# A change to a kernel

A Trainium2 kernel in Tile for eight cores. Each change is traced through the code before it is run; then its result is given, and at the end why.

## The inputs

From the reference program:

~~~python
D_MODEL = 2048
BATCH = 1
SEQ = 256
DEPTH = 1
CHUNK = 64
N_MIXERS = 2
EPS = 1e-6
GLA_HEADS = 4
GLA_KEY_WIDTH = D_MODEL // 2
GLA_VAL_WIDTH = D_MODEL
GLA_DK = GLA_KEY_WIDTH // GLA_HEADS
GLA_DV = GLA_VAL_WIDTH // GLA_HEADS
GLA_GATE_RANK = 16
GLA_GATE_TEMP = 16.0
GLA_IN_WIDTH = 2 * GLA_KEY_WIDTH + 2 * GLA_VAL_WIDTH + GLA_GATE_RANK
S5_WIDTH = D_MODEL // 2
S5_GROUP = 16
S5_GROUPS = S5_WIDTH // S5_GROUP
S5_STATE = 64
S5_DT_MIN = 1e-3
S5_DT_MAX = 1e-1
S5_EIG_CLIP = -1e-4
MLP_HIDDEN = 4 * D_MODEL
kernel_name = "hybrid_gla_s5_stream_block"
~~~

The reference program's inputs, by name, type and shape, before any split over the cores:

~~~text
x: bfloat16 [1, 256, 2048]
gla_norm: bfloat16 [1, 2048]
gla_w_in: bfloat16 [1, 2048, 6160]
gla_w_gate_up: bfloat16 [1, 16, 1024]
gla_b_gate: bfloat16 [1, 1024]
gla_o_norm: bfloat16 [1, 512]
gla_w_out: bfloat16 [1, 2048, 2048]
s5_norm: bfloat16 [0, 2048]
s5_w_in: bfloat16 [0, 2048, 1024]
s5_lam_re: bfloat16 [0, 64, 64]
s5_lam_im: bfloat16 [0, 64, 64]
s5_log_dt: bfloat16 [0, 64]
s5_b_re: bfloat16 [0, 64, 64, 16]
s5_b_im: bfloat16 [0, 64, 64, 16]
s5_c_re: bfloat16 [0, 64, 16, 64]
s5_c_im: bfloat16 [0, 64, 16, 64]
s5_d: bfloat16 [0, 1024]
s5_w_out: bfloat16 [0, 1024, 4096]
mlp_norm: bfloat16 [1, 2048]
mlp_w_up: bfloat16 [1, 2048, 8192]
mlp_w_down: bfloat16 [1, 8192, 2048]
final_norm: bfloat16 [2048]
~~~

## The kernel

This version passes the check below.

~~~python
import concourse.bass as bass
from concourse import mybir
from concourse.kernels.custom_comms.operand import DstId, remote_transfer
from concourse.replica_groups import PhysicalAddress, get_dma_mask_from_physical, logical_to_physical_core_id
BF = mybir.dt.bfloat16
F32 = mybir.dt.float32
AF = mybir.ActivationFunctionType
ALU = mybir.AluOpType
ET = mybir.EngineType
EIGHT = ("core_a", "core_b", "hbm")
HEAD = ("core_a", "core_b")
EPS = 1e-6
LN16 = 2.772588722239781
D = 2048
NP = 4
W = 256 // NP
def input_shard_spec():
    return {
        "gla_w_gate_up": (None, None, HEAD),
        "gla_b_gate": (None, HEAD),
        "gla_o_norm": (None, "hbm"),
        "gla_w_out": (None, None, EIGHT),
        "mlp_norm": (None, EIGHT),
        "mlp_w_up": (None, None, EIGHT),
        "mlp_w_down": (None, EIGHT, None),
        "final_norm": (EIGHT,),
    }
def kernel(tc, ins, outs):
    nc = tc.nc
    G = [list(range(8))]
    PE, V, A, P, SP = nc.tensor, nc.vector, nc.scalar, nc.gpsimd, nc.sync
    with tc.sbuf_pool(name="sb", bufs=1) as sb, tc.psum_pool(name="ps", bufs=8) as ps:
        def tile(shape, dt, name, bufs=None):
            if bufs is None:
                return sb.tile(shape, dt, name=name)
            return sb.tile(shape, dt, name=name, tag=name.rstrip("0123456789_"), bufs=bufs)
        def bank(name):
            return ps.tile([128, 512], F32, name=name, tag="bank")
        def behind(inst, gate):
            if gate is not None:
                tc.add_manual_dep(
                    inst.ins, gate.ins.name,
                    mybir.DependencyInfo(mybir.DependencyClass.Sync, mybir.DependencyReason.DATA), reason="gate",
                )
        every_z = [tile([128, 8, 129], F32, f"every_z{t}") for t in range(2)]
        every_h = [tile([128, 8, 129], F32, f"every_h{t}") for t in range(2)]
        recv = [[tile([128, 8, W], BF, f"recv{t}_{n}") for n in range(NP)] for t in range(2)]
        peer = [tile([128, 256], BF, f"peer{t}") for t in range(2)]
        every_f = [tile([128, 8, 132], F32, f"every_f{t}") for t in range(2)]
        flat = peer + every_z + every_h + every_f + recv[0] + recv[1]
        with tc.collective(
            replica_groups=G, shared_outs=[x[:] for x in flat], sems=10 + 2 * NP
        ) as cc, tc.manual_schedule():
            sems = list(cc.sems)
            def gather(dst, src, pattern):
                s = sems.pop()
                inc = cc.remote_dma_broadcast_einops(dst[:], src, remote_sem=s, repeat=pattern)
                cc.wait_inc(s, inc, acquire=[dst[:]])
            def scatter(dst, src, pattern):
                s = sems.pop()
                inc = cc.remote_dma_broadcast_einops(dst[:], src, remote_sem=s, rearrange=pattern)
                cc.wait_inc(s, inc, acquire=[dst[:]])
            x_sb = [tile([128, D], BF, f"big{t}", 2) for t in range(2)]
            ws = tile([128, 16, 256], BF, "ws")
            wg = tile([128, 16, 16], BF, "wg")
            wv = tile([128, 16, 256], BF, "wv")
            wr = tile([128, 16, 256], BF, "wr")
            wo = tile([128, 16, 256], BF, "wo")
            wu = tile([128, 16, 1024], BF, "wu")
            wd = tile([128, 8, 2048], BF, "wd")
            gvec = tile([16, 128], BF, "gvec")
            vecs = tile([4, 128], BF, "vecs")
            wgu = tile([17, 256], BF, "wgu")
            fin = tile([128, 256], BF, "fin")
            x = ins["x"]
            A.dma_start(out=gvec[:], in_=ins["gla_norm"][0, :].rearrange("(k p) -> k p", p=128))
            A.preload_act_table_set("natural_log_exp_and_others")
            A.dma_start(out=wgu[0:16, :], in_=ins["gla_w_gate_up"][0])
            A.dma_start(out=wgu[16:17, :], in_=ins["gla_b_gate"][:, :])
            A.dma_start(out=vecs[0:2, :], in_=ins["mlp_norm"][0, :].rearrange("(k p) -> k p", p=128))
            A.dma_start(out=vecs[2:4, :], in_=ins["gla_o_norm"][0, :].rearrange("(k p) -> k p", p=128))
            for i in range(2):
                cs = slice(1024 * i, 1024 * i + 1024)
                SP.dma_start(out=x_sb[0][:, cs], in_=x[0, 0:128, cs])
            win = ins["gla_w_in"][0].rearrange("(k p) c -> p k c", p=128)
            SP.dma_start(out=wg[:], in_=win[:, :, 6144:6160])
            SP.dma_start(out=x_sb[1][:], in_=x[0, 128:256, :])
            pid = SP.partition_id()
            soff = SP.snap((pid // 2) * 256 + ((pid % 2) * (-1024) + 1024))
            voff = SP.snap(pid * 256)
            def load_win(w, off, halves=(0, 1), gate=None):
                for i in halves:
                    ks = slice(8 * i, 8 * i + 8)
                    behind(SP.dma_start(out=w[:, ks, :], in_=win[:, ks, bass.ds(off, 256)]), gate)
            load_win(ws, soff)
            load_win(wv, voff + 2048)
            load_win(wr, voff + 4096, (0,))
            wov = ins["gla_w_out"][0].rearrange("(k p) c -> p k c", p=128)
            def load_wo(i, gate=None):
                ks = slice(8 * i, 8 * i + 8)
                behind(SP.dma_start(out=wo[:, ks, :], in_=wov[:, ks, :]), gate)
            wuv = ins["mlp_w_up"][0].rearrange("(k p) c -> p k c", p=128)
            wdv = ins["mlp_w_down"][0].rearrange("(k p) c -> p k c", p=128)
            def load_wu(c, i, gate=None):
                ks, cs = slice(8 * i, 8 * i + 8), slice(c * 256, c * 256 + 256)
                behind(SP.dma_start(out=wu[:, ks, cs], in_=wuv[:, ks, cs]), gate)
            def load_wd(m, gate=None):
                behind(SP.dma_start(out=wd[:, m, :], in_=wdv[:, m, :]), gate)
            ident = tile([128, 128], BF, "ident")
            ones = tile([128, 512], BF, "ones")
            suf = tile([128, 128], BF, "suf")
            ind = tile([128, 2], BF, "ind")
            eps = tile([128, 1], F32, "eps")
            V.memset(ones[:], 1.0)
            pv = V.partition_id()
            odd = V.snap(pv % 2)
            even = V.snap(1 - pv % 2)
            col = V.snap(pv * 256)
            even_p = P.snap(1 - P.partition_id() % 2)
            V.memset(eps[:], EPS)
            P.affine_select(out=ident[:], in_=ones[:, 0:128], pattern=[[-1, 128]], compare_op=ALU.is_equal, fill=0.0, base=0, channel_multiplier=1)
            P.affine_select(out=suf[:], in_=ones[:, 0:128], pattern=[[-1, 128]], compare_op=ALU.is_gt, fill=0.0, base=0, channel_multiplier=1)
            P.memset(suf[64:128, 0:64], 0.0)
            P.memset(ind[:], 0.0)
            P.memset(ind[0:64, 0:1], 1.0)
            P.memset(ind[64:128, 1:2], 1.0)
            table = tile([128, 2, 2], F32, "table")
            P.memset(table[:, 0, 0:1], 1.0 / 16.0)
            P.memset(table[:, 0, 1:2], 0.0)
            P.memset(table[:, 1, 0:1], 0.0)
            P.memset(table[:, 1, 1:2], -LN16)
            sel = tile([128, 1, 2], F32, "sel")
            V.tensor_copy(sel[:], table[:, bass.ds(odd, 1), :])
            nh = [0]
            def heat(n):
                nh[0] += 1
                b = bank(f"heat{nh[0]}")
                for i in range(n):
                    PE.matmul(b[:], lhsT=ones[:, 0:128], rhs=ones[:], start=True, stop=True)
            heat(4)
            def rstd(out, ms, power=-0.5, scale=1.0, name="r"):
                l = tile([128, out.shape[1]], F32, f"ln_{name}")
                A.activation(l[:], ms, AF.Ln, bias=eps[:], scale=scale)
                return A.activation(out, l[:], AF.Exp, scale=power)
            def columns(src, n, name):
                b = bank(f"{name}p")
                bb = b[:].bitcast(BF)
                PE.transpose(bb[:, 0:n], src[:], ident[0:n, 0:n])
                o = tile([128, n], F32, name)
                V.tensor_copy(o[:], bb[:, 0:n])
                return o
            gcol = columns(gvec, 16, "gcol")
            xT = [tile([128, 16, 128], BF, f"xT{t}") for t in range(2)]
            rs1, bc = [None] * 2, [None] * 2
            tbs = {}
            def turn(t, hh):
                tb = bank(f"tp{t}{hh}")
                tbv = tb[:].bitcast(BF).rearrange("p (k q) -> p k q", k=8)
                for k in range(8):
                    kk = hh * 8 + k
                    PE.transpose(tbv[:, k, :], x_sb[t][:, kk * 128 : kk * 128 + 128], ident[:])
                tbs[t, hh] = tbv
            def evac(t, a, b):
                hh, n = a // 8, b - a
                V.tensor_tensor(
                    xT[t][:, a:b, :], tbs[t, hh][:, a - 8 * hh : b - 8 * hh, :],
                    gcol[:, a:b].unsqueeze(2).to_broadcast([128, n, 128]), ALU.mult,
                )
            msx = [tile([128, 2], F32, f"msx{t}") for t in range(2)]
            def square(t, i):
                junk = tile([128, 1024], BF, f"junk{t}{i}", 1)
                A.activation(junk[:], x_sb[t][:, 1024 * i : 1024 * i + 1024], AF.Square, scale=float(D) ** -0.5, accum_out=msx[t][:, i : i + 1])
            def stat(t):
                ms = tile([128, 1], F32, f"ms{t}")
                P.tensor_tensor(ms[:], msx[t][:, 0:1], msx[t][:, 1:2], ALU.add)
                rs1[t] = tile([128, 1], F32, f"rs1_{t}")
                rstd(rs1[t][:], ms[:], name=f"x{t}")
            dh, dl = {}, {}
            def rows1(t):
                dh[t] = tile([128, 128], BF, f"dh{t}")
                dl[t] = tile([128, 128], BF, f"dl{t}")
                V.tensor_scalar(dh[t][:], ident[:], rs1[t][:], None, ALU.mult)
                V.scalar_tensor_tensor(dl[t][:], ident[:], rs1[t][:], dh[t][:], ALU.mult, ALU.subtract)
            def rows2(t):
                b = bank(f"bc{t}")
                PE.matmul(b[:, 0:128], lhsT=ones[:, 0:128], rhs=dh[t][:], start=True, stop=False)
                PE.matmul(b[:, 0:128], lhsT=ones[:, 0:128], rhs=dl[t][:], start=False, stop=True)
                bc[t] = tile([128, 128], F32, f"bc{t}")
                A.activation(bc[t][:], b[:, 0:128], AF.Copy)
            def proj(t, w, n, name, b=None, ks=range(16)):
                b = b or bank(name)
                for k in ks:
                    PE.matmul(b[:, 0:n], lhsT=xT[t][:, k, :], rhs=w[:, k, :], start=(k == 0), stop=(k == 15))
                return b
            def projT(t, w, j, ks=range(16), b=None):
                b = b or bank(f"pr{t}{j}")
                for k in ks:
                    PE.matmul(b[:, 0:128], lhsT=w[:, k, j * 128 : j * 128 + 128], rhs=xT[t][:, k, :], start=(k == 0), stop=(k == 15))
                return b[:, 0:128]
            vS, la = [None] * 2, [None] * 2
            msgk = [tile([128, 256], BF, f"msgk{t}") for t in range(2)]
            pair_cols = [tile([128, 2, 256], BF, f"pair{t}") for t in range(2)]
            qT, dec, fac = [None] * 2, [None] * 2, [None] * 2
            glTs = [tile([17, 128], BF, f"glTs{t}") for t in range(2)]
            for t in range(2):
                P.memset(glTs[t][:], 1.0)
            def gates1(t, b=None):
                b = b or proj(t, wg, 16, f"pg{t}")
                gl = tile([128, 16], BF, f"gl{t}")
                A.activation(gl[:], b[:, 0:16], AF.Copy, scale=rs1[t][:])
                return gl
            def gates2(t, gl):
                tb = bank(f"glT{t}")
                tbb = tb[:].bitcast(BF)
                PE.transpose(tbb[0:16, 0:128], gl[:], ident[:])
                glT = glTs[t]
                V.tensor_copy(glT[0:16, :], tbb[0:16, 0:128])
                return glT
            us, es = {}, {}
            def gates3a(t, glT):
                u = bank(f"u{t}")
                PE.matmul(u[:, 0:256], lhsT=glT[:], rhs=wgu[:], start=True, stop=True)
                us[t] = u
            def gates3b(t):
                u = us[t]
                e = tile([128, 256], F32, f"e{t}")
                A.activation(e[:], u[:, 0:256], AF.Abs)
                A.activation(e[:], e[:], AF.Exp, scale=-1.0)
                A.activation(e[:], e[:], AF.Ln, bias=1.0)
                es[t] = e
            def gates3c(t):
                u, e = us[t], es[t]
                la[t] = tile([128, 256], BF, f"la{t}")
                V.scalar_tensor_tensor(la[t][:], u[:, 0:256], 0.0, e[:], ALU.min, ALU.subtract)
            def gates4(t):
                s = bank(f"s{t}")
                PE.matmul(s[:, 0:256], lhsT=suf[:], rhs=la[t][:], start=True, stop=True)
                for j in range(2):
                    PE.matmul(s[:, 256 + 2 * j : 258 + 2 * j], lhsT=la[t][:, j * 128 : j * 128 + 128], rhs=ind[:], start=True, stop=True)
                fac[t] = tile([128, 256], F32, f"fac{t}")
                A.activation(fac[t][:], s[:, 0:256], AF.Exp, scale=sel[:, 0, 0:1], bias=sel[:, 0, 1:2])
                dec[t] = tile([128, 4], F32, f"dec{t}")
                A.activation(dec[t][:], s[:, 256:260], AF.Exp, scale=1.0 / 16.0)
            def send_k(t, b):
                last = V.scalar_tensor_tensor(msgk[t][:], b[:, 0:256], rs1[t][:], fac[t][:], ALU.mult, ALU.mult)
                V.tensor_copy(pair_cols[t][:, bass.ds(odd, 1), :], msgk[t][:].unsqueeze(1))
                return last
            def swap(t):
                sem = sems.pop()
                for arm in tc.SwitchCoreId([ET.Pool], n=128):
                    here = arm.pa.phys
                    there = logical_to_physical_core_id(arm.logical ^ 1, arm.node_id_4, trn_type="TRN2")
                    pa = PhysicalAddress.from_phys(there)
                    mask = get_dma_mask_from_physical(here, there)
                    engines = [e for e in range(16) if mask >> e & 1][:8]
                    cc.remote_dma_fused([
                        remote_transfer(
                            dst_ids=[DstId(rid=pa.rid, pnc=pa.pnc)], dma_engine_mask=sum(1 << e for e in engines),
                            remote_sem=sem.sem, src=msgk[t][:], dst=peer[t][:],
                        )
                    ])
                cc.wait_inc(sem, 8, acquire=[peer[t][:]])
            def fetch(t, eng=V):
                where = even if eng is V else even_p
                eng.tensor_copy(pair_cols[t][:, bass.ds(where, 1), :], peer[t][:].unsqueeze(1))
            tbq = {}
            def turn_q(t):
                tb = bank(f"qT{t}")
                tbv = tb[:].bitcast(BF)[:, 0:256].rearrange("p (j q) -> p j q", j=2)
                for j in range(2):
                    PE.transpose(tbv[:, j, :], pair_cols[t][:, 1, j * 128 : j * 128 + 128], ident[:])
                tbq[t] = tbv
            def keep_q(t):
                qT[t] = tile([128, 2, 128], BF, f"qT{t}")
                A.activation(qT[t][:], tbq[t], AF.Copy)
            def values(t, b):
                vS[t] = tile([128, 256], BF, f"v{t}")
                return A.activation(vS[t][:], b[:, 0:256], AF.Copy, scale=rs1[t][:])
            sh, se = {}, {}
            def silu1(t, bv, j):
                h = tile([128, 128], F32, f"sh{t}{j}")
                e = tile([128, 128], F32, f"se{t}{j}")
                V.tensor_tensor(h[:], bv, bc[t][:], ALU.mult)
                V.tensor_scalar(e[:], h[:], -40.0, None, ALU.max)
                sh[t, j], se[t, j] = h, e
            def sigmoid(t, js):
                for j in js:
                    A.activation(se[t, j][:], se[t, j][:], AF.Exp, scale=-1.0)
                for j in js:
                    A.activation(se[t, j][:], se[t, j][:], AF.Ln, bias=1.0)
                for j in js:
                    A.activation(se[t, j][:], se[t, j][:], AF.Exp, scale=-1.0)
            def sig(t, j, stage):
                bias, scale = ((0.0, -1.0), (1.0, 1.0), (0.0, -1.0))[stage]
                A.activation(se[t, j][:], se[t, j][:], (AF.Exp, AF.Ln, AF.Exp)[stage], bias=bias, scale=scale)
            wz = {}
            def weigh(t, j):
                wz[t, j] = tile([128, 128], F32, f"wz{t}{j}")
                V.scalar_tensor_tensor(wz[t, j][:], sh[t, j][:], vcol[:, 2 + j : 3 + j], oTs[t][:, j, :], ALU.mult, ALU.mult)
            states = {}
            msgz, o2, oTs = [None] * 2, [None] * 2, [None] * 2
            pbs = {}
            def outer(t):
                for c in range(2):
                    rws = slice(64 * c, 64 * c + 64)
                    pb = bank(f"pb{t}{c}")
                    for j in range(2):
                        PE.matmul(pb[:, j * 256 : j * 256 + 256], lhsT=pair_cols[t][rws, 0, j * 128 : j * 128 + 128], rhs=vS[t][rws, :], start=True, stop=True)
                    pbs[t, c] = pb
            def accumulate(t, c, js=(0, 1)):
                pb = pbs[t, c]
                if (t, c) == (0, 0):
                    S = tile([128, 2, 256], BF, f"S{t}{c}")
                    A.activation(S[:], pb[:].rearrange("p (j v) -> p j v", j=2), AF.Copy)
                    states[t, c] = S
                    return
                if 0 in js:
                    states[t, c] = tile([128, 2, 256], BF, f"S{t}{c}")
                before = states[(t, c - 1) if c else (t - 1, 1)]
                for j in js:
                    V.scalar_tensor_tensor(
                        states[t, c][:, j, :], before[:, j, :], dec[t][:, 2 * j + c : 2 * j + c + 1],
                        pb[:, j * 256 : j * 256 + 256], ALU.mult, ALU.add,
                    )
            oQs = {}
            P11 = tile([128, 2, 256], BF, "P11")
            qd = tile([128, 2, 64], BF, "qd")
            def tail_terms():
                A.activation(P11[:], pbs[1, 1][:].rearrange("p (j v) -> p j v", j=2), AF.Copy)
                for j in range(2):
                    V.tensor_scalar(qd[:, j, :], qT[1][:, j, 64:128], dec[1][:, 2 * j + 1 : 2 * j + 2], None, ALU.mult)
            def gla_tail():
                for dst in (oTs[1], oQs[1]):
                    for jj in range(2):
                        terms = [(P11, j, qT[1][:, j, 64:128]) for j in range(2)] + [(states[1, 0], j, qd[:, j, :]) for j in range(2)]
                        for i, (S, j, q) in enumerate(terms):
                            PE.matmul(
                                dst[:, jj, 64:128], lhsT=S[:, j, jj * 128 : jj * 128 + 128], rhs=q,
                                start=(i == 0), stop=(i == 3),
                            )
            def gla(t, c):
                if c == 0:
                    oTs[t] = bank(f"oT{t}")[:, 0:256].rearrange("p (j q) -> p j q", j=2)
                    oQs[t] = bank(f"oQ{t}")[:, 0:256].rearrange("p (j q) -> p j q", j=2)
                rws = slice(64 * c, 64 * c + 64)
                for dst in (oTs[t], oQs[t]):
                    for jj in range(2):
                        for j in range(2):
                            PE.matmul(
                                dst[:, jj, rws], lhsT=states[t, c][:, j, jj * 128 : jj * 128 + 128], rhs=qT[t][:, j, rws],
                                start=(j == 0), stop=(j == 1),
                            )
            def moment1(t):
                msgz[t] = tile([128, 129], F32, f"msgz{t}")
                o2[t] = tile([128, 2, 128], BF, f"o2{t}")
                A.activation(o2[t][:], oQs[t], AF.Square)
            def moment2(t):
                sp = bank(f"sp{t}")
                for j in range(2):
                    PE.matmul(sp[:, 0:1], lhsT=o2[t][:, j, :], rhs=ones[:, 0:1], start=(j == 0), stop=(j == 1))
                return A.activation(msgz[t][:, 128:129], sp[:, 0:1], AF.Copy)
            def blend(t, j):
                return V.tensor_tensor(msgz[t][:, j * 64 : j * 64 + 64].bitcast(BF), wz[t, j][:], se[t, j][:], ALU.mult)
            def send_z(t):
                gather(every_z[t], msgz[t][:], "R p f -> S p R f")
            h1 = [None] * 2
            hb = [None] * 2
            msgh = [None] * 2
            late = {}
            rhs_ = {}
            def wout1(t):
                szv = every_z[t][:, :, 128:129].rearrange("p (h two) o -> p h (two o)", two=2)
                ssh = tile([128, 4], F32, f"ssh{t}")
                V.tensor_tensor(ssh[:], szv[:, :, 0], szv[:, :, 1], ALU.add)
                rh = tile([128, 4], F32, f"rh{t}")
                rstd(rh[:], ssh[:], scale=1.0 / 512.0, name=f"z{t}")
                rhs_[t] = rh
            def wout2(t):
                ez = every_z[t][:].bitcast(BF)
                rh = rhs_[t]
                acc = tile([128, 256], F32, f"h1_{t}")
                hb[t] = tile([128, 256], BF, f"hb{t}")
                msgh[t] = tile([128, 129], F32, f"msgh{t}")
                for h in range(4):
                    b = bank(f"wo{t}{h}")
                    for k in range(4):
                        r, j = 2 * h + k // 2, k % 2
                        PE.matmul(
                            b[:, 0:256], lhsT=ez[:, r, j * 128 : j * 128 + 128], rhs=wo[:, r * 2 + j, :],
                            start=(k == 0), stop=(k == 3),
                        )
                    for a, n in ((0, 256),) if h < 3 else ((0, 128), (128, 128)):
                        cs = slice(a, a + n)
                        V.scalar_tensor_tensor(
                            hb[t][:, cs] if h == 3 else acc[:, cs], b[:, cs], rh[:, h : h + 1],
                            x_sb[t][:, bass.ds(col + a, n)] if h == 0 else acc[:, cs], ALU.mult, ALU.add,
                        )
                    if h == 3:
                        h1[t] = tile([128, 256], F32, f"h1f_{t}")
                        late[t] = lambda b=b, h=h: V.scalar_tensor_tensor(h1[t][:], b[:, 0:256], rh[:, h : h + 1], acc[:], ALU.mult, ALU.add)
            def send_h(t):
                for j in range(2):
                    tb = bank(f"hT{t}{j}")
                    tbv = tb[:].bitcast(BF)[:, 0:128]
                    PE.transpose(tbv, hb[t][:, j * 128 : j * 128 + 128], ident[:])
                    last = V.tensor_scalar(msgh[t][:, 64 * j : 64 * j + 64].bitcast(BF), tbv, vcol[:, j : j + 1], None, ALU.mult)
                j1 = tile([128, 256], BF, f"jj{t}", 1)
                A.activation(j1[:], hb[t][:], AF.Square, scale=float(D) ** -0.5, accum_out=msgh[t][:, 128:129])
                gather(every_h[t], msgh[t][:], "R p f -> S p R f")
                return last
            aT = tile([128, 8, 256], BF, "aT")
            rsq = [None] * 2
            def up_scale(t):
                ss = tile([128, 1], F32, f"ss2_{t}")
                V.reduce_sum(ss[:], every_h[t][:, :, 128], axis=mybir.AxisListType.X)
                r = tile([128, 1], F32, f"rsq{t}")
                rstd(r[:], ss[:], power=-1.0, name=f"h{t}")
                rsq[t] = r
            def up_mm(t, m, mid=None):
                eh = every_h[t][:].bitcast(BF)
                b = bank(f"up{t}{m}")
                for k in range(16):
                    if k == 8 and mid:
                        mid()
                    PE.matmul(
                        b[:, 0:128], lhsT=wu[:, k, m * 128 : m * 128 + 128],
                        rhs=eh[:, k // 2, (k % 2) * 128 : (k % 2) * 128 + 128], start=(k == 0), stop=(k == 15),
                    )
                return b
            def up_ev(t, m, b):
                rl = tile([128, 128], F32, f"rl{t}{m}", 4)
                A.activation(rl[:], b[:, 0:128], AF.Relu)
                V.tensor_tensor(aT[:, m, t * 128 : t * 128 + 128], b[:, 0:128], rl[:], ALU.mult)
            def up(t, ms, mid=None):
                for m in ms:
                    up_ev(t, m, up_mm(t, m, mid))
            wdv4 = wd[:].rearrange("p m (s n c) -> p m s n c", s=8, n=NP)
            def down_mm(t, b, n, m):
                PE.matmul(
                    b[:].rearrange("p (s c) -> p s c", s=8), lhsT=aT[:, m, t * 128 : t * 128 + 128],
                    rhs=wdv4[:, m, :, n, :], start=(m == 0), stop=(m == 7),
                )
            def down_send(t, b, n):
                y = tile([128, 8 * W], BF, f"y{t}{n}", 5)
                A.activation(y[:, 0 : 4 * W], b[:, 0 : 4 * W], AF.Copy, scale=rsq[t][:])
                V.tensor_scalar(y[:, 4 * W :], b[:, 4 * W :], rsq[t][:], None, ALU.mult)
                scatter(recv[t][n], y[:], "R p (S c) -> S p R c")
            def down_split(t, n):
                bb = [bank(f"dn{t}{n}{i}") for i in range(2)]
                for m in range(8):
                    for i in range(2):
                        PE.matmul(
                            bb[i][:, 0 : 4 * W].rearrange("p (s c) -> p s c", s=4), lhsT=aT[:, m, t * 128 : t * 128 + 128],
                            rhs=wdv4[:, m, 4 * i : 4 * i + 4, n, :], start=(m == 0), stop=(m == 7),
                        )
                return bb
            def split_send(t, bb, n):
                y = tile([128, 8 * W], BF, f"y{t}{n}", 5)
                A.activation(y[:, 0 : 4 * W], bb[0][:, 0 : 4 * W], AF.Copy, scale=rsq[t][:])
                V.tensor_scalar(y[:, 4 * W :], bb[1][:, 0 : 4 * W], rsq[t][:], None, ALU.mult)
                scatter(recv[t][n], y[:], "R p (S c) -> S p R c")
            msgfa = [tile([128, 96], F32, f"msgfa{t}") for t in range(2)]
            msgfb = [tile([128, 36], F32, f"msgfb{t}") for t in range(2)]
            h2 = [tile([128, 256], F32, f"h2_{t}") for t in range(2)]
            def piece(t, n, s):
                cs = slice(n * W, n * W + W)
                V.tensor_tensor(h2[t][:, cs], s, h1[t][:, cs], ALU.add)
                j2 = tile([128, W], BF, f"jk{t}{n}", 2)
                A.activation(j2[:], h2[t][:, cs], AF.Square, scale=float(D) ** -0.5, accum_out=msgfb[t][:, 32 + n : 33 + n])
                dst = msgfa[t][:, 32 * n : 32 * n + 32] if n < 3 else msgfb[t][:, 0:32]
                done = V.tensor_tensor(dst.bitcast(BF), h2[t][:, cs], fin[:, cs], ALU.mult)
                if n == 2:
                    gather(every_f[t][:, :, 0:96], msgfa[t][:], "R p f -> S p R f")
                if n == 3:
                    gather(every_f[t][:, :, 96:132], msgfb[t][:], "R p f -> S p R f")
                return done
            def sum_pe(t, n):
                b = bank(f"fs{t}{n}")
                for r in range(8):
                    PE.matmul(b[:, 0:W], lhsT=ident[:], rhs=recv[t][n][:, r, :], start=(r == 0), stop=(r == 7))
                return piece(t, n, b[:, 0:W])
            def sum_v(t, n):
                s = tile([128, W], F32, f"rs{t}{n}", 2)
                V.reduce_sum(s[:], recv[t][n][:].rearrange("p r c -> p c r"), axis=mybir.AxisListType.X)
                piece(t, n, s[:])
            finals = {}
            def last1(t):
                tot = tile([128, 1], F32, f"tot{t}")
                V.reduce_sum(tot[:], every_f[t][:, :, 128:132], axis=mybir.AxisListType.XY)
                r = tile([128, 1], F32, f"rs3_{t}")
                rstd(r[:], tot[:], name=f"f{t}")
                o = tile([128, D], BF, f"big{2 + t}", 2)[:].rearrange("p (r f) -> p r f", r=8)
                ef = every_f[t][:].bitcast(BF)
                finals[t] = (r, o, ef)
            def scale(t, a, b, eng):
                r, o, ef = finals[t]
                if eng is V:
                    V.tensor_scalar(o[:, a:b, :], ef[:, a:b, 0:256], r[:], None, ALU.mult)
                else:
                    A.activation(o[:, a:b, :], ef[:, a:b, 0:256], AF.Copy, scale=r[:])
            def store(t, a, b, gate=None):
                behind(SP.dma_start(
                    out=outs[0][0, t * 128 : t * 128 + 128, 256 * a : 256 * b].rearrange("p (r f) -> p r f", r=b - a),
                    in_=finals[t][1][:, a:b, :],
                ), gate)
            square(0, 0)
            turn(0, 0)
            evac(0, 0, 8)
            square(0, 1)
            turn(0, 1)
            stat(0)
            evac(0, 8, 16)
            pg0 = proj(0, wg, 16, "pg0", None, range(8))
            heat(3)
            gl0 = gates1(0, proj(0, wg, 16, "pg0", pg0, range(8, 16)))
            glT0 = gates2(0, gl0)
            turn(1, 0)
            gates3a(0, glT0)
            gates3b(0)
            evac(1, 0, 8)
            b0 = proj(0, ws, 256, "ps0", None, range(13))
            gates3c(0)
            gates4(0)
            proj(0, ws, 256, "ps0", b0, range(13, 16))
            turn(1, 1)
            k0 = send_k(0, b0)
            load_win(wr, voff + 4096, (1,), k0)
            load_wo(0)
            load_wo(1)
            swap(0)
            evac(1, 8, 12)
            v0 = proj(0, wv, 256, "pv0", None, range(8))
            square(1, 0)
            rows1(0)
            evac(1, 12, 16)
            square(1, 1)
            stat(1)
            b1 = proj(1, ws, 256, "ps1", None, range(2))
            proj(0, wv, 256, "pv0", v0, range(8, 16))
            values(0, v0)
            gl1 = gates1(1)
            rows2(0)
            fetch(0)
            turn_q(0)
            outer(0)
            accumulate(0, 0)
            keep_q(0)
            r00 = bank("pr00")
            r01 = bank("pr01")
            lo, hi = range(8), range(8, 16)
            projT(0, wr, 0, lo, r00)
            projT(0, wr, 1, lo, r01)
            accumulate(0, 1)
            glT1 = gates2(1, gl1)
            projT(0, wr, 0, hi, r00)
            silu1(0, r00[:, 0:128], 0)
            projT(0, wr, 1, hi, r01)
            silu1(0, r01[:, 0:128], 1)
            gates3a(1, glT1)
            gla(0, 0)
            gla(0, 1)
            vcol = columns(vecs, 4, "vcol")
            sig(0, 0, 0)
            sig(0, 1, 0)
            sig(0, 0, 1)
            sig(0, 1, 1)
            moment1(0)
            sig(0, 0, 2)
            sig(0, 1, 2)
            weigh(0, 0)
            weigh(0, 1)
            proj(1, ws, 256, "ps1", b1, range(2, 7))
            blend(0, 0)
            z0 = blend(0, 1)
            z0 = moment2(0)
            gates3b(1)
            send_z(0)
            gates3c(1)
            proj(1, ws, 256, "ps1", b1, range(7, 16))
            v1 = proj(1, wv, 256, "pv1", None, range(6))
            gates4(1)
            rows1(1)
            proj(1, wv, 256, "pv1", v1, range(6, 11))
            wout1(0)
            k1 = send_k(1, b1)
            swap(1)
            load_wu(0, 0)
            load_wu(0, 1, z0)
            load_wu(1, 0, k1)
            wout2(0)
            fetch(1, P)
            proj(1, wv, 256, "pv1", v1, range(11, 16))
            values(1, v1)
            turn_q(1)
            hh0 = send_h(0)
            load_wu(1, 1, hh0)
            load_wu(2, 0, hh0)
            keep_q(1)
            r10 = bank("pr10")
            projT(1, wr, 0, lo, r10)
            outer(1)
            accumulate(1, 0)
            tail_terms()
            projT(1, wr, 0, hi, r10)
            rows2(1)
            silu1(1, r10[:, 0:128], 0)
            r11 = projT(1, wr, 1)
            gla(1, 0)
            silu1(1, r11, 1)
            sig(1, 0, 0)
            sig(1, 0, 1)
            gla_tail()
            moment1(1)
            sig(1, 1, 0)
            sig(1, 0, 2)
            sig(1, 1, 1)
            sig(1, 1, 2)
            weigh(1, 0)
            weigh(1, 1)
            blend(1, 0)
            z1 = blend(1, 1)
            up(0, (0,), lambda: moment2(1))
            send_z(1)
            late[0]()
            load_wu(2, 1, z1)
            load_wu(3, 0)
            up_scale(0)
            up(0, (1, 2))
            wout1(1)
            b = up_mm(0, 3)
            wout2(1)
            up_ev(0, 3, b)
            box = []
            up(0, (4,), lambda: box.append(send_h(1)))
            hh1 = box[0]
            late[1]()
            load_wu(3, 1, hh1)
            up(0, (5,))
            SP.dma_start(out=fin[:], in_=ins["final_norm"][:].partition_broadcast(128))
            for m in range(8):
                            load_wd(m)
            up_scale(1)
            up(1, (0, 1, 2, 3))
            up(0, (6, 7))
            up(1, (4, 5, 6, 7))
            bs = [bank(f"dn0{n}") for n in range(NP)]
            for m in range(8):
                for n in range(NP):
                    down_mm(0, bs[n], n, m)
            for n in range(NP):
                down_send(0, bs[n], n)
            bb = down_split(1, 0)
            sum_v(0, 0)
            sum_v(0, 1)
            split_send(1, bb, 0)
            bb = down_split(1, 1)
            sum_v(0, 2)
            sum_v(0, 3)
            split_send(1, bb, 1)
            bb = down_split(1, 2)
            sum_pe(1, 0)
            split_send(1, bb, 2)
            bb = down_split(1, 3)
            split_send(1, bb, 3)
            last1(0)
            sum_pe(1, 1)
            sum_pe(1, 2)
            scale(0, 0, 4, V)
            gate = sum_pe(1, 3)
            scale(0, 4, 8, V)
            store(0, 0, 4, gate)
            store(0, 4, 8, gate)
            last1(1)
            for a, b in ((0, 2), (2, 4), (4, 8)):
                scale(1, a, b, V)
                store(1, a, b)
~~~

## The check

Each version is built for the chip and then run in the instruction-level simulator with its race detector on. The run must end, and the outputs must be finite and agree with the reference within bounds. A version can fail by a data race, a semaphore race, a deadlock, NaN or inf, wrong values, a read of memory that it has not written, or a refusal by the build. The simulator fills memory that was never written with NaN and refuses most reads of bytes that still belong to an earlier tile. Tile gives a tile its slot at its first write; tiles of one tag take their slots in the order in which the code first writes them, while other ready work may be reordered; a deadlock over slots is found when the kernel is built. The race detector takes semaphore waits and drains, with what follows from them, as order. Queue order serves between TensorE's matmuls and transposes, except in the row-tile case below; on another engine it does not order a compute instruction's write after an earlier compute instruction's read, whatever the distance. It also counts as data races, when nothing orders them, two engines on one PSUM bank and 32-partition quadrant, reads included; two matmuls from different row tiles of one tiling mode into one bank and quadrant; and two Pool instructions in which different Q7 cores both read or both write the same 16 partitions, the cores being counted from each operand's start partition. A wait on an engine's compute instruction covers its earlier compute instructions. Most reads of SBUF or PSUM bytes last written under another tensor's name are refused, padding included.

## Change 1, to the kernel above

~~~diff
--- before.py
+++ after.py
@@ -353,7 +353,7 @@
             def moment1(t):
                 msgz[t] = tile([128, 129], F32, f"msgz{t}")
                 o2[t] = tile([128, 2, 128], BF, f"o2{t}")
-                A.activation(o2[t][:], oQs[t], AF.Square)
+                V.tensor_tensor(o2[t][:], oQs[t], oQs[t], ALU.mult)
             def moment2(t):
                 sp = bank(f"sp{t}")
                 for j in range(2):
@@ -389,7 +389,7 @@
                             b[:, 0:256], lhsT=ez[:, r, j * 128 : j * 128 + 128], rhs=wo[:, r * 2 + j, :],
                             start=(k == 0), stop=(k == 3),
                         )
-                    for a, n in ((0, 256),) if h < 3 else ((0, 128), (128, 128)):
+                    for a, n in ((0, 128), (128, 128)):
                         cs = slice(a, a + n)
                         V.scalar_tensor_tensor(
                             hb[t][:, cs] if h == 3 else acc[:, cs], b[:, cs], rh[:, h : h + 1],
@@ -540,6 +540,7 @@
             values(0, v0)
             gl1 = gates1(1)
             rows2(0)
+            vcol = columns(vecs, 4, "vcol")
             fetch(0)
             turn_q(0)
             outer(0)
@@ -559,24 +560,23 @@
             gates3a(1, glT1)
             gla(0, 0)
             gla(0, 1)
-            vcol = columns(vecs, 4, "vcol")
+            moment1(0)
             sig(0, 0, 0)
+            sig(0, 0, 1)
             sig(0, 1, 0)
-            sig(0, 0, 1)
+            sig(0, 0, 2)
             sig(0, 1, 1)
-            moment1(0)
-            sig(0, 0, 2)
             sig(0, 1, 2)
             weigh(0, 0)
             weigh(0, 1)
-            proj(1, ws, 256, "ps1", b1, range(2, 7))
+            proj(1, ws, 256, "ps1", b1, range(2, 6))
             blend(0, 0)
             z0 = blend(0, 1)
             z0 = moment2(0)
             gates3b(1)
             send_z(0)
             gates3c(1)
-            proj(1, ws, 256, "ps1", b1, range(7, 16))
+            proj(1, ws, 256, "ps1", b1, range(6, 16))
             v1 = proj(1, wv, 256, "pv1", None, range(6))
             gates4(1)
             rows1(1)
@@ -610,13 +610,13 @@
             sig(1, 0, 0)
             sig(1, 0, 1)
             gla_tail()
-            moment1(1)
             sig(1, 1, 0)
             sig(1, 0, 2)
             sig(1, 1, 1)
             sig(1, 1, 2)
             weigh(1, 0)
             weigh(1, 1)
+            moment1(1)
             blend(1, 0)
             z1 = blend(1, 1)
             up(0, (0,), lambda: moment2(1))
~~~

### Trace

1. Hunks in order.
 - `moment1`: ScalarE Square of `oQs[t]` becomes a VectorE `tensor_tensor` with `oQs[t]` as both inputs, into `o2[t]` (SBUF, BF, [128,2,128]).
 - `wout2`: all four heads evacuate in two 128-column pieces, touching `acc`, `hb`, `x_sb` and bank `wo{t}{h}`.
 - `vcol = columns(...)` moves ahead of `fetch(0)`, so bank `vcolp` is first written earlier.
 - `moment1(0)` precedes the `sig` calls, which are reordered; the `ps1` split becomes 2..5 and 6..15.
 - `moment1(1)` moves after `weigh(1, 1)`.

2. `wout2`. For h=0, a=0 reads `x_sb[t][:, bass.ds(col + 0, 128)]` and a=128 reads `col + 128`. The largest `col` is 7*256 = 1792, so the last read ends at 1792+128+128 = 2048, inside D. Each piece writes its own half of `acc`; h=1 and h=2 update the halves in place, and h=3 writes both halves of `hb`. `late[t]` then reads all 256 columns of `acc`, all written by h=2. Every instruction has one PSUM input, `b[:, cs]`, with `rh` and the other tensor in SBUF.

3. `vcol` earlier. Who writes `vecs`? The two `A.dma_start` lines on `vecs[0:2]` and `vecs[2:4]`, at the start. `ident` is built before `gcol`. The name is bound before `weigh(0, 0)` and `send_h` use it. The transpose gives [128,4] in bf16, as before.

4. Bank slots at the new position. Which banks are held when `vcolp` is first written? `ps1` (opened by `range(2)`) stays open; `pv0` ends at `values(0, v0)`, `pg1` at `gates1(1)`, `bc0` at its Copy, and none of those waits for a later bank. `vcolp` itself ends at its `V.tensor_copy`. Later, around `gla(0, 1)`, the holders are `ps1`, `u1`, `oT0`, `oQ0`, plus `pr00` and `pr01` until `silu1`. That is six of eight, and `sp0` fits. No cycle appears.

5. The `ps1` group: k runs 0,1, then 2..5, then 6..15. `start` is true only at k=0 and `stop` at k=15, so 16 products still accumulate; no index is lost or doubled.

6. The `sig` order for t=0: j=0 runs stages 0,1,2 and j=1 runs 0,1,2, interleaved as 00, 01, 10, 02, 11, 12. Each stage updates `se[t, j]` after the one it needs. Could `weigh` stall? It needs `sh`, `vcol` and `oTs`, none produced by `sig`.

7. Is `msgz[t]` created before it is used? `blend` and `moment2` index `msgz[t]`; `moment1(0)` and `moment1(1)` both still come before their `blend`. For t=1, `moment2(1)` runs inside `up(0, (0,), ...)`, after `o2[1]` is written. `gla_tail` has filled columns 64:128 of `oQs[1]`, and `gla(1, 0)` columns 0:64, before VectorE reads them, with Tile tracking the dependence.

8. Operands of the new instruction: `V.tensor_tensor(o2[t][:], oQs[t], oQs[t], ALU.mult)`. `oQs[t]` is `bank(f"oQ{t}")[:, 0:256]` rearranged, and `bank` allocates from `ps`, the PSUM pool. Both tensor inputs are therefore in PSUM. The Trainium skill's page "PSUM — Partial Sum Buffer" allows a VectorE instruction at most one tensor input from PSUM; with two, the chip takes the second as zeros and raises no error. Its exceptions are pointer scalars and the `MATCH_VALUE_LOAD` pairs, and `tensor_tensor` is neither.

9. Does another VectorE line pair two PSUM tensors? `up_ev` multiplies `b[:, 0:128]` by `rl`, an SBUF tile; `gates3c` pairs `u` with `e` in SBUF; `weigh` pairs `sh` in SBUF with `oTs`. So the new line is the only one outside the rule, and it is met on both values of t.

10. Consequence if it were let through: `o2` would be 0, `sp` 0, `msgz[:, 128]` 0, `ssh` 0, and `rh` = exp(-0.5 ln 1e-6) = 1000. The gated values would be scaled far too large: finite, but wrong. The printed lines do not show whether the builder tests this rule.

11. Weighing: the moves, slot order, indices and half-evacuations all close. One fault stands, certain on every schedule: two PSUM inputs to one VectorE instruction. A refusal at the build comes before any run, so the forecast is that the builder rejects this operand pair; the rival outcome is wrong values through a zeroed second input.

Verdict before the run: the build refuses it (chance of passing: 14 in 100).

### Result

The version was refused by the build.

~~~text
AssertionError: tensor_tensor: in0 and in1 cannot both be in PSUM; an instruction reads at most one non-scalar input from PSUM (copy one to SBUF first)
~~~

## Trying a fix

Step 8 found this fault: `in0` and `in1` in the message are the two `oQs[t]` operands in `moment1`. A repair that keeps the square on VectorE must supply one factor from SBUF; step 9 found no second such pair, so only this line changes.

~~~diff
--- before.py
+++ after.py
@@ -354,5 +354,7 @@
                 msgz[t] = tile([128, 129], F32, f"msgz{t}")
                 o2[t] = tile([128, 2, 128], BF, f"o2{t}")
-                V.tensor_tensor(o2[t][:], oQs[t], oQs[t], ALU.mult)
+                oc = tile([128, 2, 128], F32, f"oc{t}")
+                V.tensor_copy(oc[:], oQs[t])
+                V.tensor_tensor(o2[t][:], oQs[t], oc[:], ALU.mult)
             def moment2(t):
                 sp = bank(f"sp{t}")
~~~

The copy has one PSUM input and the product pairs PSUM with SBUF, so the refusal goes. An F32 copy keeps the factor unrounded, and Tile orders copy before product. The two `oc` tiles add 2 KiB per partition; the printed tiles total roughly 200,000 bytes against about 212,800 usable. No PSUM bank is added. The remaining risk is a fault in the moved calls that the refusal hid. Chance of passing: 88 in 100.

The patched version passed the check.

The run confirms that the pair in `moment1` was the only fault the check met, and the moved calls and half-evacuations passed with it. The patched version was not run on a chip. The patch cures the fault and keeps the square on VectorE. It costs one more VectorE instruction per `t` and 2 KiB per partition. ScalarE could make the copy instead, at the cost of work there.

## Why change 1 failed

A VectorE instruction may take at most one tensor input from PSUM, and naming the same tensor twice still counts as two. The rule comes from the message, and the Trainium skill's page "PSUM — Partial Sum Buffer" states it too. Before the change, `A.activation(o2[t][:], oQs[t], AF.Square)` protected this line: it forms the square from a single PSUM input on ScalarE.

On a chip. The build refuses this version, so no program exists and nothing reaches a chip.

The trace in hindsight. The forecast was right, and for the real cause. Step 8 decided it and holds: it followed `oQs[t]` back through `bank` to the PSUM pool and excluded the exceptions. Step 9 names three other lines, and its answer holds for the rest: `evac`, `send_k`, `silu1`, `accumulate`, `wout2` and its `late[t]`, and `piece` in `sum_pe` each pair one PSUM tensor with an SBUF tensor.

Step 10 left open whether the builder tests the rule; the assertion settles that.

To carry over. When an elementwise operation moves from ScalarE to VectorE, trace every tensor operand to its pool. A square written as `tensor_tensor(x, x)` counts as two PSUM inputs if `x` is in PSUM.
